# A change to a kernel

A Trainium2 kernel in raw Bass. Each change is traced through the code before it is run; then its result is given, and at the end why.

## The inputs

From the reference program:

~~~python
D_MODEL = 2048
BATCH = 1
SEQ = 256
DEPTH = 2
DEC_BATCH = 8
DEC_SEQ = 1
PAST_LEN = 2048
PAGE_SIZE = 128
MIX_WIDTH = D_MODEL
N_MEM = 256
MEM_HEADS = 4
MEM_HEAD_DIM = 128
MEM_WIDTH = MEM_HEADS * MEM_HEAD_DIM
TOK_WIDTH = MIX_WIDTH - MEM_WIDTH
FOX_HEAD_DIM = 128
FOX_HEADS = TOK_WIDTH // FOX_HEAD_DIM
RWKV_HEAD_DIM = 64
RWKV_HEADS = TOK_WIDTH // RWKV_HEAD_DIM
DECAY_LORA = 96
ICLR_LORA = 96
SHIFT_DIM = 3 * TOK_WIDTH + DECAY_LORA + ICLR_LORA
FOX_IN = 3 * TOK_WIDTH + FOX_HEADS + MEM_WIDTH + MIX_WIDTH
RWKV_IN = SHIFT_DIM + MEM_WIDTH + MIX_WIDTH
FOX_SPLITS = (TOK_WIDTH, 2 * TOK_WIDTH, 3 * TOK_WIDTH, 3 * TOK_WIDTH + FOX_HEADS, 3 * TOK_WIDTH + FOX_HEADS + MEM_WIDTH)
RWKV_SPLITS = (SHIFT_DIM, SHIFT_DIM + MEM_WIDTH)
SHIFT_SPLITS = (TOK_WIDTH, 2 * TOK_WIDTH, 3 * TOK_WIDTH, 3 * TOK_WIDTH + DECAY_LORA)
N_FOX_LAYERS = (DEPTH + 1) // 2
N_RWKV_LAYERS = DEPTH // 2
Q_BLOCK = 128
RMS_EPS = 1e-6
GN_EPS = 64e-5
NEG_INF = -1e30
~~~

The reference program's inputs, by name, type and shape:

~~~text
x_prompt: float32 [1, 256, 2048]
x_sample: float32 [8, 1, 2048]
cache_fox_k: float32 [1, 160, 128, 12, 128]
cache_fox_v: float32 [1, 160, 128, 12, 128]
cache_fox_logf: float32 [1, 160, 128, 12]
cache_mem_k: float32 [2, 8, 256, 4, 128]
cache_mem_v: float32 [2, 8, 256, 4, 128]
state_rwkv_wkv: float32 [1, 8, 24, 64, 64]
state_rwkv_shift: float32 [1, 8, 1, 4800]
page_table: int32 [8, 16]
mem_prompt: float32 [1, 256, 2048]
g_pre: float32 [2, 2048]
g_post: float32 [2, 2048]
g_mem: float32 [2, 2048]
w_mem: float32 [2, 2048, 1024]
w_o: float32 [2, 2048, 2048]
fox_w_in: float32 [1, 2048, 7180]
fox_b_f: float32 [1, 12]
rwkv_w_in: float32 [1, 2048, 7360]
rwkv_mu: float32 [1, 4800]
rwkv_w0: float32 [1, 1536]
rwkv_w_w2: float32 [1, 96, 1536]
rwkv_a0: float32 [1, 1536]
rwkv_w_a2: float32 [1, 96, 1536]
rwkv_k_k: float32 [1, 1536]
rwkv_k_a: float32 [1, 1536]
rwkv_r_k: float32 [1, 1536]
rwkv_ln_w: float32 [1, 1536]
rwkv_ln_b: float32 [1, 1536]
~~~

## The kernel

This version passes the check below. Parts that the changes do not touch are left out, as marked.

~~~python
from contextlib import ExitStack
import numpy as np
import concourse.bass as bass
from concourse import mybir
F32 = mybir.dt.float32
I32 = mybir.dt.int32
ALU = mybir.AluOpType
ACT = mybir.ActivationFunctionType
AX = mybir.AxisListType
P = 128
D = 2048
KT = D // P
NPR = 256
NS = 8
T = NPR + NS
NT = NPR // P
FH = 12
# ... lines 18 to 22 left out
LORA = 96
SHT = 38
U = 256
# ... lines 26 to 33 left out
AR = 11930
SCALE = 128.0 ** -0.5
EXPM = float(np.exp(-0.5))
RMS_EPS = 1e-6
# ... lines 38 to 40 left out
C_ID, C_ONE, C_BO, C_TRI, C_CAUS = 0, 128, 384, 512, 640
C_I64 = 768
C_REV = C_I64 + 64
C_N = C_REV + 128
# ... lines 45 to 70 left out
UNITS = [("wq", n, "q", 2 * n) for n in range(6)] + [("wqm0", n, "qm", 2 * n) for n in range(2)]
# ... lines 72 to 76 left out
    for name, unit, kind in (("wkv", 2 * n, "k"), ("wkv", 2 * n + 1, "v")):
# ... lines 78 to 100 left out
M_WO0 = 2 * len(UNITS)
UNITS += [("wo0", n, "wo", 2 * n) for n in range(8)]
M_OF = {(u[2], u[3] + t): 2 * n + t for n, u in enumerate(UNITS) for t in range(2)}
M_LORA, M_QM1, M_RKV, M_G1, M_WO1 = 88, 90, 94, 130, 146
U_LORA, U_QM1, U_G1, U_WO1 = 44, 46, 48, 56
# ... lines 106 to 108 left out
STREAMS = (0, 1, 2, 3, MS, 4, 5, 6, 7)
# ... lines 110 to 122 left out
CST = [sum(NCH[:n]) for n in range(N_STREAMS + 1)]
# ... lines 124 to 126 left out
        at_ = KST[n_ - 1] + 4 + 2 * c_ if c_ < 3 else KST[n_] + c_ - 3
        SPREAD_AT.setdefault(at_, []).append((n_, c_))
# ... lines 129 to 135 stand in the diff
for n_ in range(N_STREAMS):
    V_COPIES.append(c_)
# ... lines 138 to 151 left out
def trunk_step(nc, I, O):
    ctx = ExitStack()
    with ctx:
        def sb(name, shape, dt=F32):
            return ctx.enter_context(nc.sbuf_tensor(name, shape, dt))
        sems = {}
        def sem(name):
            if name not in sems:
                sems[name] = ctx.enter_context(nc.semaphore(name))
            return sems[name]
        xT = sb("xT", [P, KT, T])
        qT = xT
        hT = sb("hT", [P, KT, T])
        oT = sb("oT", [P, KT, T])
        gT = sb("gT", [P, KT, T])
        wring = sb("wring", [P, 2, KT * U])
        kvr = sb("kvr", [P, 2 * (RUNIT + VUNIT)])
        cst = sb("cst", [P, C_N])
# ... lines 170 to 178 left out
        arena = sb("arena", [P, AR])
        class Region:
            def __init__(self, ap, size):
                self.ap, self.size, self.at = ap, size, 0
            def take(self, *shape, parts=P):
                n = int(np.prod(shape))
                a = self.ap[0:parts, self.at:self.at + n]
                self.at += n
                assert self.at <= self.size, (self.at, self.size)
                if len(shape) == 1:
                    return a
                names = "abcd"[:len(shape)]
                return a.rearrange(f"p ({' '.join(names)}) -> p {' '.join(names)}",
                                   **{x: s for x, s in zip(names, shape)})
        psum = ctx.enter_context(nc.psum_tensor("psum", [P, 8, 512], F32))
        A, B, Wp, Y = (psum[:, n, :] for n in (2, 3, 4, 7))
# ... lines 195 to 203 left out
        ones = cst[:, C_ONE:C_ONE + P]
# ... lines 205 to 212 left out
        r0 = Region(arena, AR)
        DS = r0.take(NS * PAGES * FH)
        qb = r0.take(2, FH * P)
# ... lines 216 to 221 stand in the diff
        ov = r0.take(4 * P)
        dm = r0.take(2, NPR, parts=FH)
        dT = r0.take(NPR, parts=FH)
        fpT = r0.take(T, parts=FH)
        ftmp = r0.take(T, parts=FH)
        frow = r0.take(NT, FH)
        rs = r0.take(T)
# ... lines 229 to 234 left out
        m12 = r0.take(1)
        dg = r0.take(32)
        ps = r0.take(32)
        rdenM = r0.take(NS, MH)
        o1M = r0.take(NS, MH)
# ... lines 240 to 251 stand in the diff
        qT1 = r1.take(MH, T)
        wlT = r1.take(2, T)
# ... lines 254 to 256 left out
        sx = r1.take(3, T)
# ... lines 258 to 279 left out
        shout = r1.take(SHT, 1 + NS)
        S1, Ps1, mx1, dg1, ps1, mb1, rden1 = (r1.take(8) for _ in range(7))
# ... lines 282 to 287 stand in the diff
        Pp1 = rg.take(2, NPR)
        PT1 = rg.take(2, NPR)
        rg1 = Region(gflat, KT * T)
# ... lines 291 to 298 left out
        yT = rg1.take(T)
# ... lines 300 to 308 left out
        gpre = lambda l: gvec[:, 0, l, :]
        gpost = lambda l: gvec[:, 1, l, :]
# ... lines 311 to 317 left out
            def do(self, ins):
                self.n += 1
                ins.then_inc(self.s, 1)
                self.eng.wait_ge(self.s, val(self.i, self.per, self.n))
# ... lines 322 to 327 left out
        near = nc.dram_tensor("near", (4, 8, BLK * BLK), F32, kind="Internal").ap()
        solvedU = nc.dram_tensor("solved_u", (4, 8, BLK * BLK), F32, kind="Internal").ap()
        solvedT = nc.dram_tensor("solved_t", (4, 8, BLK * BLK), F32, kind="Internal").ap()
# ... lines 331 to 337 stand in the diff
                dst = wring[:, slot, :]
                if isinstance(index, int):
# ... lines 340 to 343 left out
            def units(arr, count, m0):
                with sp.Fori(0, count // 2) as i:
                    for j in range(2):
                        index = sp.snap(i * 2 + j)
                        sp.wait_ge(sem("p_done"), val(i, 4, m0 + 2 * j - 2))
                        unit(arr, index, j)
            for u, (name, index, kind, first) in enumerate(UNITS):
                if u >= 2:
                    sp.wait_ge(sem("p_done"), 2 * u - 2)
                unit(I[name], index, u % 2, "w0_full")
                if u == 1:
                    sp.dma_start(gflat[:, 0:KT * NMEM], I["memT"].rearrange("p k t -> p (k t)")).then_inc(sem("mem_in"), 16)
                    sp.dma_start(bf[:, :], I["bf"]).then_inc(sem("vec_in2"), 16)
                    sp.dma_start(muL[:, :], I["muL"]).then_inc(sem("vec_in2"), 16)
                    sp.dma_start(lnv[:, :, :].rearrange("p a b -> p (a b)"), I["lnv"]).then_inc(sem("vec_in2"), 16)
                    sp.dma_start(shL[:, :, :], I["shL"]).then_inc(sem("vec_in2"), 16)
                if (kind, first) == ("k", 0):
                    sp.wait_ge(sem("p_done"), M_OF["m0", 7] + 1)
                    sp.dma_start(gflat[:, 0:KT * NMEM], I["memT"].rearrange("p k t -> p (k t)")).then_inc(sem("mem_in2"), 16)
                if (kind, first) == ("wo", 2):
# ... lines 364 to 366 left out
                    sp.dma_start(xT[:, :, :], I["xT"]).then_inc(sem("x_in2"), 16)
            sp.wait_ge(sem("p_done"), M_LORA - 2)
            unit(I["wl"], 0, 0)
            sp.wait_ge(sem("p_done"), M_LORA)
            unit(I["wl"], 1, 1)
            sp.wait_ge(sem("p_done"), M_LORA + 1)
            unit(I["wqm1"], 0, 0)
            sp.wait_ge(sem("p_done"), M_LORA + 2)
# ... lines 375 to 383 left out
            sp.wait_ge(sem("p_done"), M_QM1 + 4)
# ... lines 385 to 405 left out
                    sp.wait_ge(sem("p_done"), M_RKV + 3 * (o + 2))
# ... lines 407 to 412 left out
        def _(pool):
# ... lines 414 to 458 left out
        def _(pe):
            mm = nc.tensor.matmul
            def tile(m, rhs, n):
                u, t, slot = m // 2, m % 2, m // 2 % 2
                if t == 0:
                    pe.wait_ge(sem(f"w0_full{slot}"), 16 * (u // 2 + 1))
                w = wring[:, slot, :].rearrange("p (k n) -> p k n", k=KT)
                pe.wait_ge(sem("p_free"), m + 1)
# ... lines 467 to 472 stand in the diff
                    w = wring[:, j, 0:KT * tiles * width].rearrange("p (k n) -> p k n", k=KT)
                    for t in range(tiles):
                        m = m0 + j * tiles + t
                        pe.wait_ge(sem("p_free"), val(i, 2 * tiles, m + 1))
                        for k in range(KT):
                            last = mm(psum[0:width, m % 2, 0:n], w[:, k, t * width:(t + 1) * width], rhs[:, k, 0:n],
                                      start=(k == 0), stop=(k == KT - 1))
                        last.then_inc(sem("p_done"), 1)
            def sum_squares(o, buf, n):
                for k in range(KT):
                    if k % 4 == 0:
                        pe.wait_ge(sem("n_sq"), 4 * o + k // 4 + 1)
                    last = mm(A[:, 0:n], ones, buf[:, k, 0:n], start=(k == 0), stop=(k == KT - 1))
                last.then_inc(sem("n_ss"), 1)
# ... lines 487 to 508 left out
            def weigh(o, values, causal, PTw):
# ... lines 510 to 514 left out
                mm(Y[:, q0:NPR], values[:, 0, :], PTw[:, 0, q0:NPR], start=True, stop=False)
                mm(Y[:, q0:NPR], values[:, 1, :], PTw[:, 1, q0:NPR], start=False, stop=True).then_inc(sem("at_y"), 1)
            def forget(n):
                if n == 0:
# ... lines 519 to 535 stand in the diff
                for t in range(NT):
                    last = nc.tensor.transpose(B[:, t * P:(t + 1) * P], mvT[:, h, t * P:(t + 1) * P], ident)
                last.then_inc(sem("mr_t"), 1)
            def value_rows(n):
                pe.wait_ge(sem("p_free"), M_OF["v", 2 * n + 1] + 1 + 2)
                pe.wait_ge(sem(B_FREE["vr", n][0]), B_FREE["vr", n][1])
# ... lines 542 to 546 left out
            def self_scores():
# ... lines 548 to 550 left out
                mm(Y[:, FH * NS:2 * FH * NS], cst[0:FH, C_ONE:C_ONE + P], fd.rearrange("p h s -> p (h s)"),
                   start=True, stop=True).then_inc(sem("self_y"), 1)
            def step(name, *at):
                if name == "unit":
                    _, _, kind, first = UNITS[at[0]]
# ... lines 556 to 562 stand in the diff
                elif name == "f":
                    forget(at[0])
                elif name == "mr":
                    memory_rows(*at)
                elif name == "vr":
                    value_rows(at[0])
                elif name == "self":
                    self_scores()
                elif name == "S":
                    h = at[0] - MH
                    if h < 0:
                        if at[0] == 0:
                            pe.wait_ge(sem("p_free"), M_OF["m0", 3] + 1 + 2)
                            pe.wait_ge(sem("lf_d"), 3)
                        scores(at[0], kmT[:, at[0], :], qT[:, FH + at[0], 0:NPR], False)
                    else:
                        pe.wait_ge(sem("p_free"), M_OF["k", h // 2 * 2 + 1] + 1 + 2)
                        scores(at[0], kvp[:, h % 2, 0:NPR], qT[:, h, 0:NPR], True)
                elif name == "T":
                    pe.wait_ge(sem(B_FREE["T", at[0]][0]), B_FREE["T", at[0]][1])
                    turn_weights(at[0], at[0] >= MH, Pp)
# ... lines 584 to 590 stand in the diff
                        pe.wait_ge(sem("vr_out"), (at[0] - MH) // 2 + 1)
                        weigh(at[0], vrow[:, at[0] % 2, :, :], True, PT)
            def spread_queries(n, c):
                x, nth = STREAMS[n], CST[n] + c
                pe.wait_ge(sem("qb_c"), nth)
                if nth == 0:
                    pe.wait_ge(sem("lf_d"), 3)
                if x == MS and c == 0:
                    pe.wait_ge(sem("p_free"), M_OF["qm", 3] + 1 + 2)
# ... lines 600 to 603 left out
            def largest(n):
# ... lines 605 to 607 left out
                nc.tensor.transpose(A[0:nh, 0:P], mx[:, 0:nh], ident).then_inc(sem("sm_mt"), 1)
            def spread_largest(n):
                nh = 32 if STREAMS[n] == MS else FH
                pe.wait_ge(sem("sm_dg"), n + 1)
                mm(A[:, 256:256 + nh], cst[0:nh, C_ONE:C_ONE + P], dg[0:nh, 0:nh], start=True, stop=True).then_inc(sem("sm_mb"), 1)
            def denominators(n):
                nh = 32 if STREAMS[n] == MS else FH
                pe.wait_ge(sem("sm_ps"), n + 1)
                mm(A[:, 256:256 + nh], ones, ps[:, 0:nh], start=True, stop=True).then_inc(sem("sm_den"), 1)
# ... lines 617 to 645 left out
            def memory_samples():
                with pe.Fori(0, NS // 2) as i:
                    for j in range(2):
                        pe.wait_ge(sem("ms_qd"), val(i, 2, j + 1))
                        mm(Wp, ones, qd1, start=True, stop=True).then_inc(sem("ms_qb"), 1)
                        pe.wait_ge(sem("ms_mx"), val(i, 2, j + 1))
                        nc.tensor.transpose(B[0:MH, 0:P], mx1[:, 0:MH], ident).then_inc(sem("ms_mt"), 1)
# ... lines 653 to 656 left out
                        mm(A[:, 256:256 + MH], ones, ps1[:, 0:MH], start=True, stop=True).then_inc(sem("ms_den"), 1)
                        pe.wait_ge(sem(f"v_full{j}"), val(i, 16, 16 * (NK // VRING + 1)))
                        for g in range(2):
                            for h in range(MH):
                                last = mm(Y[:, h:h + 1], vring[:, j, g * 512 + h * P:g * 512 + (h + 1) * P],
                                          Ps1[:, g * MH + h:g * MH + h + 1],
                                          start=(g == 0 and h == 0), stop=(g == 1), skip_group_check=True)
# ... lines 664 to 672 stand in the diff
                    pe.wait_ge(sem("pt_in"), 48)
                    for h in range(FH):
                        last = mm((Wp, Xp, Vp)[h // 4][:, h % 4 * P:(h % 4 + 1) * P], LF[:, h:PAGE_W:FH], cst[:, C_REV:C_REV + P],
                                  start=True, stop=True)
                    last.then_inc(sem("lf_t"), 1)
                if u == 4:
                    pe.wait_ge(sem("lf_fs"), 1)
                    for c in range(3):
                        out, cols = (Wp, Xp, Vp)[c], slice(c * 512, (c + 1) * 512)
                        mm(out, cst[:, C_TRI:C_TRI + P], lfT[:, cols], start=True, stop=False)
                        mm(out, ones, Fs[:, cols], start=False, stop=True).then_inc(sem("d_t"), 1)
            pe.wait_ge(sem("p_free"), M_OF["q", 11] + 1 + 2)
            for c in range(FH // 4):
                spread_queries(0, c)
            for slot in range(SLOTS):
# ... lines 688 to 699 left out
                for x in SLOT_STEPS[slot]:
                    step(*x)
                for x in SPREAD_AT.get(slot, ()):
                    spread_queries(*x)
            turn_outputs(*V_ENDS[SLOTS])
# ... lines 705 to 714 stand in the diff
                o = MH + FH + h
                if h == 0:
# ... lines 717 to 721 left out
            def turn_of(o):
# ... lines 723 to 725 left out
                def project_part(n):
# ... lines 727 to 731 left out
                    if n % 4 == 0:
                        pe.wait_ge(sem("p_free"), m + 1)
# ... lines 734 to 736 left out
                    if n % 4 == 3:
                        last.then_inc(sem("p_done"), 1)
# ... lines 739 to 796 left out
                def level_d(n):
# ... lines 798 to 802 left out
                    for q in range(4):
                        x, at0, W = X[:, q // 2, :], (q % 2) * 256, Wsb[:, q * P:(q + 1) * P]
                        if n == 0:
                            U = TU16[:, q, P:2 * P]
# ... lines 807 to 908 left out
            with pe.Fori(0, 4) as i:
                project(i, U_G1, M_G1, hT, T)
# ... lines 911 to 917 stand in the diff
            act.dma_start(wfb, I["wf"]).then_inc(sem("wf_in"), 16)
            act.sem_inc(sem("p_free"), 2)
            def tile_out(i, per, m, dst, n, func=ACT.Copy, scale=1.0, width=P, then=None):
                act.wait_ge(sem("p_done"), val(i, per, m + 1))
                ac(dst, psum[0:width, m % 2, 0:n], func, scale=scale).then_inc(sem("p_free"), 1)
            def dyn(buf, i, k):
                return buf[:, bass.ds(i + k, 1), :].rearrange("p a t -> p (a t)")
# ... lines 925 to 930 stand in the diff
                    act.wait_ge(sem("stored_mem"), 32)
                    act.wait_ge(sem("mr_t"), MH)
                act.wait_ge(sem("p_done"), m + 1)
                ac(kmT[:, n, :] if n < MH else mvT[:, n - MH, :], psum[:, m % 2, 0:NMEM], ACT.Copy).then_inc(sem("p_free"), 1)
                if n == 2 * MH - 1:
                    act.wait_ge(sem("p_free"), m + 1 + 2)
                    act.dma_start(O["mk"][layer], kmT[:, :, :].rearrange("p h t -> p (h t)")).then_inc(sem("stored_mem"), 16)
                    act.dma_start(O["mv"][layer], mvT.rearrange("p h t -> p (h t)")).then_inc(sem("stored_mem"), 16)
            def kv_tile(kind, m, n):
# ... lines 940 to 945 left out
                act.wait_ge(sem("p_done"), m + 1)
                ac(kvp[:, b, :], psum[:, m % 2, 0:T], ACT.Copy)
                ac((kS, vS)[kind == "v"][:, n, :], psum[:, m % 2, NPR:T], ACT.Copy).then_inc(sem("p_free"), 1)
                if j == 1:
                    act.wait_ge(sem("p_free"), m + 1 + 2)
# ... lines 951 to 959 left out
            def turned(o, causal, PTw):
                act.wait_ge(sem("at_t"), o + 1)
                act.wait_ge(sem("at_y"), o)
                if causal:
                    ac(PTw[:, 0, :], B[:, 0:NPR], ACT.Copy)
                    ac(PTw[:, 1, P:NPR], B[:, NPR + P:2 * NPR], ACT.Copy).then_inc(sem("at_pt"), 1)
                else:
                    ac(PTw[:, :, :].rearrange("p a t -> p (a t)"), B[:, :], ACT.Copy).then_inc(sem("at_pt"), 1)
            def weighed(o, dst):
                act.wait_ge(sem("at_y"), o + 1)
                ac(dst, Y[:, 0:NPR], ACT.Copy).then_inc(sem("at_o"), 1)
            def step(name, *at):
                if name == "unit":
                    _, _, kind, first = UNITS[at[0]]
                    for t in range(2):
                        m, n = 2 * at[0] + t, first + t
                        if kind in ("m0", "m1"):
                            memory_tile(int(kind[1]), m, n)
                        elif kind in ("k", "v"):
                            kv_tile(kind, m, n)
                        elif kind == "g":
                            if n == 0:
                                act.wait_ge(sem("p_done"), M_MEM1 + 1)
                            tile_out(None, 1, m, gT[:, n, :], T, func=ACT.Silu)
# ... lines 984 to 1001 stand in the diff
                    if layer:
                        act.wait_ge(sem("at_y"), MH)
                    ac(vmr[:, :, h, :], B[:, 0:NPR].rearrange("p (t n) -> p t n", t=NT), ACT.Copy).then_inc(sem("mr_out"), 1)
                elif name == "vr":
                    act.wait_ge(sem("vr_t"), at[0] + 1)
                    act.wait_ge(sem("at_y"), MH + 2 * at[0] if at[0] else 0)
                    ac(vrow, B.rearrange("p (h t n) -> p h t n", h=2, t=NT), ACT.Copy).then_inc(sem("vr_out"), 1)
                elif name == "S":
                    exponents(at[0], at[0] >= MH, Pp, nm, rsum)
                elif name == "T":
                    turned(at[0], at[0] >= MH, PT)
                elif name == "O":
                    weighed(at[0], oT[:, at[0] - MH if at[0] >= MH else FH + at[0], 0:NPR])
            def queries_out(n, c):
                x, nth = STREAMS[n], CST[n] + c
                act.wait_ge(sem("qb_t"), nth + 1)
# ... lines 1018 to 1023 left out
                ac(qb[:, n % 2, c % 3 * 512:(c % 3 + 1) * 512], Wp, ACT.Copy).then_inc(sem("qb_c"), 1)
            def keys_exponents(n):
# ... lines 1026 to 1028 left out
                if STREAMS[n] == MS:
                    ac(PM[:, 0:64], SM.rearrange("p t c -> p (t c)"), ACT.Exp).then_inc(sem("sm_e"), 1)
# ... lines 1031 to 1056 left out
            for u in range(6):
# ... lines 1058 to 1060 left out
                if u == 2:
                    act.wait_ge(sem("lf_t"), 1)
                    act.wait_ge(sem("n_ss"), 2)
# ... lines 1064 to 1066 left out
                if u == 4:
                    for c in range(3):
                        act.wait_ge(sem("d_t"), c + 1)
                        ac(DS.rearrange("p (n h) -> p h n", h=FH)[:, 4 * c:4 * c + 4, :],
                           (Wp, Xp, Vp)[c].rearrange("p (h n) -> p h n", h=4), ACT.Copy).then_inc(sem("lf_d"), 1)
            for c in range(FH // 4):
                queries_out(0, c)
            nth = 0
            for slot in range(SLOTS + 1):
# ... lines 1076 to 1086 left out
                for x in SPREAD_AT.get(slot, ()):
                    queries_out(*x)
            act.wait_ge(sem("mg_in"), 1)
            ac(e1, e1, ACT.Exp)
# ... lines 1091 to 1101 stand in the diff
            act.wait_ge(sem("lr_s"), 1)
            ac(wlT[0:LORA, 0, :], sx[0:LORA, 0, :], ACT.Tanh)
            ac(wlT[0:LORA, 1, :], sx[0:LORA, 1, :], ACT.Copy).then_inc(sem("lr_out"), 1)
# ... lines 1105 to 1112 left out
            def turn_of(o):
# ... lines 1114 to 1121 left out
                def projected(t):
# ... lines 1123 to 1129 left out
                    act.wait_ge(sem("p_done"), m + 1)
                    ac(pb[:, t, 1:T + 1], psum[:, m % 2, 0:T], ACT.Copy)
                    ac(shout[:, 3 * (o + 2) + t, :], psum[:, m % 2, NPR - 1:T], ACT.Copy)
                    ac(pm[:, t, :], psum[:, m % 2, 0:T], ACT.Copy, scale=om[:, b, t:t + 1]).then_inc(sem("p_free"), 1)
# ... lines 1134 to 1172 left out
                if prepare:
# ... lines 1174 to 1178 left out
                    ac(lw[:, NPR:T], lw[:, NPR:T], ACT.Exp, scale=-EXPM).then_inc(sem("ex_out"), 1)
# ... lines 1180 to 1194 left out
                if prepare:
                    act.wait_ge(sem("ss_out"), o + 2)
                    act.dma_start(O["ws"][o + 1], s0[:, a, :]).then_inc(sem(f"pair_stored{a}"), 16)
                if solve:
                    act.wait_ge(sem("st_out"), o + 1)
                    act.dma_start(O["wp"][o], ST).then_inc(sem("pair_stored_p"), 16)
# ... lines 1201 to 1203 left out
            act.dma_start(O["sh"], shout[:, :, :].rearrange("p a b -> p (a b)")).then_inc(sem("stored_sh"), 16)
            act.wait_ge(sem("pair_done"), RP)
            with act.Fori(0, 4) as i:
# ... lines 1207 to 1219 stand in the diff
                act.wait_ge(sem(f"pair_stored{j}"), 16 * RP // 2)
            act.wait_ge(sem("pair_stored_p"), 16 * RP)
        @block.vector
        def _(dve):
            v_ = nc.vector
            tt, ts, stt = v_.tensor_tensor, v_.tensor_scalar, v_.scalar_tensor_tensor
# ... lines 1226 to 1231 stand in the diff
                dve.wait_ge(sem("n_ss"), o + 1)
                ts(buf[:, 0:n], A[:, 0:n], 1.0 / D, RMS_EPS, ALU.mult, ALU.add).then_inc(sem("n_ms"), 1)
                dve.wait_ge(sem("n_rt"), o + 1)
                ch.do(v_.reciprocal(buf[:, 0:n], buf[:, 0:n]))
            def scaled_rows(dst, src, n, g, buf):
# ... lines 1237 to 1242 stand in the diff
                for t in range(NT):
                    nk = P * (t + 1) if causal else NMEM
                    last = v_.tensor_reduce(nm_[:, t:t + 1], Xp[:, t * NPR:t * NPR + nk], AX.X, ALU.max, negate=True)
                last.then_inc(sem("at_m"), 1)
            def weights(o, causal, Pw, rsum_, rinv_):
                dve.wait_ge(sem("at_e"), o + 1)
                ch.do(v_.reciprocal(rinv_, rsum_))
                for t in range(NT):
                    nk = P * (t + 1) if causal else NMEM
                    last = ts(Pw[:, t, 0:nk], Pw[:, t, 0:nk], rinv_[:, t:t + 1], None, ALU.mult)
                last.then_inc(sem("at_p"), 1)
            def decays_of(o):
# ... lines 1255 to 1261 stand in the diff
                ts(dm[:, 1, :], dT, sel, -1.0, ALU.mult, ALU.mult).then_inc(sem("at_in"), 1)
# ... lines 1263 to 1278 stand in the diff
                    weights(at[0], at[0] >= MH, Pp, rsum, rinv)
                    if at[0] >= MH:
                        decays_of(at[0] + 1)
                elif name == "dm":
                    decays_of(at[0])
                elif name == "mn":
                    dve.wait_ge(sem("mem_in2"), 16)
# ... lines 1286 to 1292 stand in the diff
                    dve.wait_ge(sem("self_y"), 1)
                    v_.tensor_copy(selfS.rearrange("p h s -> p (h s)"), Y[:, 0:FH * NS])
                    v_.tensor_copy(fS.rearrange("p h s -> p (h s)"), Y[:, FH * NS:2 * FH * NS]).then_inc(sem("self_out"), 1)
                elif name == "gp":
                    c = at[0]
                    dve.wait_ge(sem("p_free"), M_OF["g", 4 * c + 3] + 1 + 2)
                    dve.wait_ge(sem("at_o"), MH + FH)
                    tt(gT[:, 4 * c:4 * c + 4, 0:NPR], oT[:, 4 * c:4 * c + 4, 0:NPR], gT[:, 4 * c:4 * c + 4, 0:NPR],
                       ALU.mult).then_inc(sem("gp_out"), 1)
# ... lines 1302 to 1377 left out
            def memory_samples():
                with dve.Fori(0, NS // 2) as i:
                    ch.enter(i, 2 * 3)
                    for j in range(2):
                        s = i * 2 + (NPR + j)
                        q = qT1[:, :, bass.ds(s, 1)]
                        tt(qd1.rearrange("p (h n) -> p h n", h=MH), ident.unsqueeze(1).to_broadcast([P, MH, P]),
                           q.to_broadcast([P, MH, P]), ALU.mult).then_inc(sem("ms_qd"), 1)
# ... lines 1386 to 1397 left out
                        ts(dg1[0:MH, 0:MH], ident[0:MH, 0:MH], m121[0:MH, 0:1], None, ALU.mult).then_inc(sem("ms_dg"), 1)
# ... lines 1399 to 1401 left out
                        tt(s3, s3, mb1[:, 0:MH].unsqueeze(1).to_broadcast([P, 2, MH]), ALU.subtract).then_inc(sem("ms_sub"), 1)
                        dve.wait_ge(sem("ms_e"), val(i, 2, j + 1))
                        v_.tensor_reduce(ps1[:, 0:MH], Ps1.rearrange("p (g h) -> p h g", h=MH), AX.X, ALU.add).then_inc(sem("ms_ps"), 1)
# ... lines 1405 to 1410 left out
            def gated(n, samples):
                dve.wait_ge(sem("ms_free"), samples + 2)
                dve.wait_ge(sem("p_free"), n)
# ... lines 1414 to 1438 stand in the diff
            v_.memset(Ps[:, :, PAGES * FH:], 0.0)
            ch.do(v_.memset(starts, 1.0))
            ch.do(v_.memset(starts.rearrange("p (n g) -> p n g", g=PAGES)[:, :, 0:1], 0.0))
            inverse_root(1, NMEM, rsm)
# ... lines 1443 to 1445 left out
            tt(Fs, Fs, lfT, ALU.subtract).then_inc(sem("lf_fs"), 1)
            for slot in range(SLOTS):
# ... lines 1448 to 1460 left out
                for x in SLOT_STEPS[slot]:
                    step(*x)
            merge()
# ... lines 1464 to 1473 stand in the diff
                p_ = p_[0:rows_, :]
                cur = p_[:, 1:T + 1]
                tt(df[0:rows_, 0:NPR], p_[:, 0:NPR], cur[:, 0:NPR], ALU.subtract)
                ch.do(tt(df[0:rows_, NPR:T], prev, cur[:, NPR:T], ALU.subtract))
                ch.do(stt(sx[0:rows_, x, :], df[0:rows_, :], mu, cur, ALU.mult, ALU.add))
                return v_.tensor_copy(dst, p_[:, NPR:T + 1])
            dve.wait_ge(sem("p_free"), M_LORA + 2 + 2)
# ... lines 1481 to 1485 left out
            dve.wait_ge(sem("p_free"), M_QM1 + 4 + 2)
# ... lines 1487 to 1491 left out
            def turn_of(o):
# ... lines 1493 to 1513 left out
                    dve.wait_ge(sem("p_free"), M_RKV + 3 * (o + 1) + 3 + 2)
# ... lines 1515 to 1610 left out
                if solve:
                    dve.wait_ge(sem("y_y"), 2 * o + 1)
                    stt(S0p, Xp[:, 256:256 + P], sc4[:, b, 1:2], blockones, ALU.mult, ALU.mult).then_inc(sem("st_in"), 1)
                if prepare:
                    dve.wait_ge(sem("z_y"), 3 * (o + 1) + 1)
                    ch.do(tt(zt, x3(A), bs(bb), ALU.mult))
                    dve.sem_inc(sem("z_used"), 1)
# ... lines 1618 to 1620 left out
                    dve.sem_inc(sem("z_used"), 1)
                    tt(s3, s3, zt, ALU.add).then_inc(sem("ss_out"), 1)
# ... lines 1623 to 1627 left out
                    v_.tensor_reduce(ys[:, a, :], x3(Z[:, 1, :]), AX.X, ALU.add).then_inc(sem("prepared"), 1)
                if solve:
# ... lines 1630 to 1632 left out
                    v_.tensor_copy(yT[:, NPR:T], ys[:, b, :]).then_inc(sem("gn_in"), 1)
                    dve.wait_ge(sem("pair_stored_p"), 16 * o)
                    dve.wait_ge(sem("st_in"), o + 1)
                    ch.do(tt(ST, S0p, Xp[:, 256 + P:512], ALU.add))
                    stt(ST, ST, sc4[:, b, 3:4], blockones, ALU.mult, ALU.mult).then_inc(sem("st_out"), 1)
            dve.wait_ge(sem("masks_in"), 16)
# ... lines 1639 to 1645 stand in the diff
    import concourse.bacc as bacc
    from concourse.bass_utils import run_bass_kernel_spmd as run
    x = {k: np.asarray(v) for k, v in inputs.items()}
    def tiles(a):
# ... lines 1650 to 1657 left out
    A_["xT"] = tiles(np.concatenate([x["x_prompt"][0], x["x_sample"][:, 0]], 0).T)
# ... lines 1659 to 1666 left out
    at = 3 * tw + FH
# ... lines 1668 to 1673 left out
    at = 3 * tw + 2 * LORA
# ... lines 1675 to 1701 left out
    arrays, I, O = {}, {}, {}
    for n, a in A_.items():
        a = np.ascontiguousarray(a)
        arrays["in_" + n] = a
        I[n] = nc.dram_tensor("in_" + n, a.shape, mybir.dt.from_np(a.dtype), kind="ExternalInput").ap()
    for n, shape in _OUTS.items():
        O[n] = nc.dram_tensor("out_" + n, shape, F32, kind="ExternalOutput").ap()
# ... lines 1709 to 1726 left out
~~~

## The check

Each version is built for the chip and then run in the instruction-level simulator with its race detector on. The run must end, and the outputs must be finite and agree with the reference within bounds. A version can fail by a data race, a semaphore race, a deadlock, NaN or inf, wrong values, a read of memory that it has not written, or a refusal by the build. The simulator fills memory that was never written with NaN and refuses most reads of bytes that still belong to an earlier tile.

## Change 1, to the kernel above

~~~diff
--- before.py
+++ after.py
@@ -129,7 +129,7 @@
 B_FREE, b_ = {}, None
 for x_ in STEPS0:
     after_ = {"mr": lambda l, h: ("mr_out", l * MH + h + 1), "T": lambda o: ("at_pt", o + 1),
-              "vr": lambda n: ("vr_out", n + 1), "f": lambda n: ("f_row", 1) if n == 1 else None}.get(x_[0])
+              "vr": lambda n: ("vr_out", n + 1), "f": lambda n: ("f_act", 3) if n == 1 else None}.get(x_[0])
     if after_ and after_(*x_[1:]):
         B_FREE[x_], b_ = b_, after_(*x_[1:])
 V_ENDS, V_COPIES, c_ = {}, [], 0
@@ -216,6 +216,7 @@
         S = r0.take(2, PAGES * FH)
         Ps = r0.take(2, PAGES * FH + 24)
         kvp = r0.take(4, T)
+        evict_at = r0.at
         vrow = r0.take(2, NT, P)
         Pp = r0.take(2, NPR)
         PT = r0.take(2, NPR)
@@ -240,12 +241,17 @@
         nm = r0.take(2)
         rsum = r0.take(2)
         rinv = r0.take(2)
+        gsq = r0.take(KT)
         prod = mvT[:, 0, 0:FH * NS].rearrange("p (h s) -> p h s", h=FH)
         fd = ftmp[:, 0:FH * NS].rearrange("p (h s) -> p h s", h=FH)
         fS = mvT[:, 1, 0:FH * NS].rearrange("p (h s) -> p h s", h=FH)
         LF = DS
         lfT, Fs = oflat[:, 0:PAGE_W], oflat[:, PAGE_W:2 * PAGE_W]
         starts = qb[:, 1, :]
+        re = Region(arena[:, evict_at:evict_at + 4 * 512], 4 * 512)
+        sq0 = re.take(2, T)
+        acc0, accg, accx, prx, inv2 = (re.take(T) for _ in range(5))
+        inss, rsx = rs, sq0[:, 0, :]
         rm = Region(qb[:, 1, :], PAGE_W)
         mf, mall, e1, e2, den, num = (rm.take(FH, NS) for _ in range(6))
         r1 = Region(arena, AR)
@@ -282,6 +288,7 @@
         m121 = r1.take(1)
         nm1, rsum1, rinv1 = (r1.take(2) for _ in range(3))
         rs1 = r1.take(T)
+        sq1, acc1 = sx[:, 0:2, :], sx[:, 2, :]
         rg = Region(gflat, KT * T)
         qd1 = rg.take(MH * P)
         qb1 = rg.take(MH * P)
@@ -331,7 +338,8 @@
         block = ctx.enter_context(nc.Block())
         @block.sync
         def _(sp):
-            sp.dma_start(xT[:, :, :], I["xT"]).then_inc(sem("x_in"), 16)
+            for c in range(4):
+                sp.dma_start(xT[:, 4 * c:4 * c + 4, :], I["xT"][:, 4 * c:4 * c + 4, :]).then_inc(sem(f"x_in{c}"), 16)
             sp.dma_start(cst[:, :], I["consts"]).then_inc(sem("const_in"), 16)
             sp.dma_start(gvec[:, :, :, :].rearrange("p a l k -> p (a l k)"), I["gvec"]).then_inc(sem("vec_in"), 16)
             def unit(arr, index, slot, full="w_full"):
@@ -467,6 +475,30 @@
                 for k in range(KT):
                     last = mm(psum[:, m % 2, 0:n], w[:, k, t * P:(t + 1) * P], rhs[:, k, 0:n], start=(k == 0), stop=(k == KT - 1))
                 last.then_inc(sem("p_done"), 1)
+            def norm_tile(m, after, n):
+                u, t, slot = m // 2, m % 2, m // 2 % 2
+                if t == 0:
+                    pe.wait_ge(sem(f"w0_full{slot}"), 16 * (u // 2 + 1))
+                w = wring[:, slot, :].rearrange("p (k n) -> p k n", k=KT)
+                pe.wait_ge(sem("p_free"), m + 1)
+                for k in range(KT):
+                    if k % 4 == 0:
+                        pe.wait_ge(sem("h_out"), after + k // 4 + 1)
+                    last = mm(psum[:, m % 2, 0:n], w[:, k, t * P:(t + 1) * P], hT[:, k, 0:n], start=(k == 0), stop=(k == KT - 1))
+                last.then_inc(sem("p_done"), 1)
+            def lora_tiles(after):
+                for t in range(2):
+                    pe.wait_ge(sem(f"w_full{t}"), 16)
+                    pe.wait_ge(sem("p_free"), M_LORA + t + 1)
+                for k in range(KT):
+                    if k % 4 == 0:
+                        pe.wait_ge(sem("h_out"), after + k // 4 + 1)
+                    for t in range(2):
+                        m = M_LORA + t
+                        w = wring[:, t, 0:KT * LORA].rearrange("p (k n) -> p k n", k=KT)
+                        last = mm(psum[0:LORA, m % 2, 0:T], w[:, k, :], hT[:, k, :], start=(k == 0), stop=(k == KT - 1))
+                        if k == KT - 1:
+                            last.then_inc(sem("p_done"), 1)
             def project(i, base_u, m0, rhs, n, width=P, tiles=2, srcs=None):
                 for j in range(2):
                     pe.wait_ge(sem(f"w_full{j}"), val(i, 16, 16 * ((base_u - U_LORA) // 2 + 1)))
@@ -519,17 +551,17 @@
                     pe.wait_ge(sem("wf_in"), 16)
                     for k in range(KT):
                         last = mm(Y[0:FH, 0:T], wfb[:, k, :], hT[:, k, :], start=(k == 0), stop=(k == KT - 1))
-                    last.then_inc(sem("f_y"), 1)
+                    last.then_inc(sem("f_mm"), 1)
                 elif n == 1:
-                    pe.wait_ge(sem("f_out"), 1)
+                    pe.wait_ge(sem("f_vec"), 2)
                     for t in range(NT):
                         last = nc.tensor.transpose(B[:, t * FH:(t + 1) * FH], fpT[:, t * P:(t + 1) * P], ident[0:FH, 0:FH])
-                    last.then_inc(sem("f_t"), 1)
+                    last.then_inc(sem("f_mm"), 1)
                 else:
-                    pe.wait_ge(sem("f_row"), 1)
+                    pe.wait_ge(sem("f_act"), 3)
                     mm(Y[0:FH, 0:P], frow[:, 0, :], cst[:, C_TRI:C_TRI + P], start=True, stop=False)
                     mm(Y[0:FH, 0:P], frow[:, 1, :], ones, start=False, stop=True)
-                    mm(Y[0:FH, P:2 * P], frow[:, 1, :], cst[:, C_TRI:C_TRI + P], start=True, stop=True).then_inc(sem("d_y"), 1)
+                    mm(Y[0:FH, P:2 * P], frow[:, 1, :], cst[:, C_TRI:C_TRI + P], start=True, stop=True).then_inc(sem("f_mm"), 1)
             def memory_rows(layer, h):
                 pe.wait_ge(sem("p_free"), M_OF[f"m{layer}", MH + h] + 1 + 2)
                 pe.wait_ge(sem(B_FREE["mr", layer, h][0]), B_FREE["mr", layer, h][1])
@@ -556,7 +588,7 @@
                     for t in range(2):
                         if kind in ("m0", "m1"):
                             if t == 0:
-                                pe.wait_ge(sem("n_out"), 2 if kind == "m0" else 3)
+                                pe.wait_ge(sem("n_out"), 1 if kind == "m0" else 2)
                             tile(2 * at[0] + t, memv, NMEM)
                         else:
                             tile(2 * at[0] + t, hT, T)
@@ -584,7 +616,7 @@
                 elif name == "O":
                     if at[0] < MH:
                         if at[0] == 0:
-                            pe.wait_ge(sem("d_out"), 1)
+                            pe.wait_ge(sem("f_act"), 4)
                             pe.wait_ge(sem("mr_out"), MH)
                         weigh(at[0], vmr[:, :, at[0], :], False, PT)
                     else:
@@ -664,9 +696,12 @@
                         last.then_inc(sem("ms_pv"), 1)
             pe.wait_ge(sem("const_in"), 16)
             sum_squares(0, hT, T)
-            pe.wait_ge(sem("n_out"), 1)
             for u in range(6):
-                step("unit", u)
+                if u == 0:
+                    norm_tile(0, 0, T)
+                    tile(1, hT, T)
+                else:
+                    step("unit", u)
                 if u == 1:
                     sum_squares(1, oT, NMEM)
                 if u == 2:
@@ -705,10 +740,10 @@
             pe.wait_ge(sem("u_out"), 1)
             for m in range(M_WO0, M_WO0 + 16):
                 tile(m, gT, T)
-            sum_squares(2, hT, T)
-            sum_squares(3, hT, T)
-            pe.wait_ge(sem("n_out"), 5)
-            project(None, U_LORA, M_LORA, hT, T, width=LORA, tiles=1)
+            for n, (out, total) in enumerate(((A, acc0), (B, accg), (Wp, accx))):
+                pe.wait_ge(sem("n_acc"), n + 1)
+                mm(out[:, 0:T], ones, total, start=True, stop=True).then_inc(sem("n_ss"), 1)
+            lora_tiles(4)
             project(None, U_QM1, M_QM1, hT, T)
             pe.wait_ge(sem("p_free"), M_QM1 + 4 + 2)
             for h in range(MH):
@@ -911,7 +946,8 @@
             pe.wait_ge(sem("u_out"), 2)
             with pe.Fori(0, 4) as i:
                 project(i, U_WO1, M_WO1, gT, T)
-            sum_squares(4, hT, T)
+            pe.wait_ge(sem("n_acc"), 4)
+            mm(A[:, 0:T], ones, acc1, start=True, stop=True).then_inc(sem("n_ss"), 1)
         @block.scalar
         def _(act):
             ac = nc.scalar.activation
@@ -925,6 +961,13 @@
             def root(o, buf):
                 act.wait_ge(sem("n_ms"), o + 1)
                 ac(buf, buf, ACT.Sqrt).then_inc(sem("n_rt"), 1)
+            def output_tile(layer, m, n):
+                sq, nth = (sq0, sq1)[layer], 16 * layer + n
+                act.wait_ge(sem("p_done"), m + 1)
+                ac(oT[:, n, :], psum[:, m % 2, 0:T], ACT.Copy, scale=gpost(layer)[:, n:n + 1])
+                if n >= 2:
+                    act.wait_ge(sem("sq_used"), nth - 1)
+                ac(sq[:, n % 2, :], psum[:, m % 2, 0:T], ACT.Square).then_inc(sem("p_free"), 1)
             def memory_tile(layer, m, n):
                 if layer and n == 0:
                     act.wait_ge(sem("at_s"), MH)
@@ -984,18 +1027,18 @@
                         else:
                             tile_out(None, 1, m, qT[:, n if kind == "q" else FH + n, :], T, scale=SCALE)
                 elif name == "f" and at[0] == 0:
-                    act.wait_ge(sem("f_abs"), 1)
-                    ac(ftmp, ftmp, ACT.Exp, scale=-1.0).then_inc(sem("f_e"), 1)
-                    act.wait_ge(sem("f_e"), 1)
-                    ac(ftmp, ftmp, ACT.Ln, bias=1.0).then_inc(sem("f_ln"), 1)
-                    act.wait_ge(sem("f_out"), 1)
+                    act.wait_ge(sem("f_vec"), 1)
+                    ac(ftmp, ftmp, ACT.Exp, scale=-1.0).then_inc(sem("f_act"), 1)
+                    act.wait_ge(sem("f_act"), 1)
+                    ac(ftmp, ftmp, ACT.Ln, bias=1.0).then_inc(sem("f_act"), 1)
+                    act.wait_ge(sem("f_vec"), 2)
                     act.dma_start(O["lf"], fpT).then_inc(sem("stored_lf"), 16)
                 elif name == "f" and at[0] == 1:
-                    act.wait_ge(sem("f_t"), 1)
-                    ac(frow.rearrange("p t h -> p (t h)"), B[:, 0:NT * FH], ACT.Copy).then_inc(sem("f_row"), 1)
+                    act.wait_ge(sem("f_mm"), 2)
+                    ac(frow.rearrange("p t h -> p (t h)"), B[:, 0:NT * FH], ACT.Copy).then_inc(sem("f_act"), 1)
                 elif name == "f":
-                    act.wait_ge(sem("d_y"), 1)
-                    ac(dT, Y[0:FH, 0:NPR], ACT.Copy).then_inc(sem("d_out"), 1)
+                    act.wait_ge(sem("f_mm"), 3)
+                    ac(dT, Y[0:FH, 0:NPR], ACT.Copy).then_inc(sem("f_act"), 1)
                 elif name == "mr":
                     layer, h = at
                     act.wait_ge(sem("mr_t"), layer * MH + h + 1)
@@ -1091,11 +1134,13 @@
             ac(e2, e2, ACT.Exp).then_inc(sem("mg_e"), 1)
             act.wait_ge(sem("u_out"), 1)
             for n in range(16):
-                tile_out(None, 1, M_WO0 + n, oT[:, n, :], T)
-            root(2, rs)
+                output_tile(0, M_WO0 + n, n)
+            act.wait_ge(sem("n_ms"), 3)
+            ac(rsx, inv2, ACT.Sqrt).then_inc(sem("n_rt"), 1)
+            act.wait_ge(sem("n_ms"), 4)
+            ac(inv2, inv2, ACT.Sqrt).then_inc(sem("n_rt"), 1)
             act.wait_ge(sem("stored_kv"), 32 * FH // 2)
             act.wait_ge(sem("stored_mem"), 64)
-            root(3, rs)
             act.wait_ge(sem("lr_free"), 1)
             for t in range(2):
                 tile_out(None, 2, M_LORA + t, pb[0:LORA, t, 1:T + 1], T, width=LORA)
@@ -1207,13 +1252,14 @@
                 for t in range(4):
                     tile_out(i, 4, M_G1 + t, dyn(gT, i * 4, t), T, func=ACT.Silu)
             act.wait_ge(sem("u_out"), 2)
-            with act.Fori(0, 4) as i:
-                for t in range(4):
-                    tile_out(i, 4, M_WO1 + t, dyn(oT, i * 4, t), T)
+            for n in range(16):
+                output_tile(1, M_WO1 + n, n)
             root(4, rs1)
-            act.wait_ge(sem("x_out"), 2)
-            act.dma_start(O["yT"], xT[:, :, :].rearrange("p k t -> p (k t)")).then_inc(sem("stored_y"), 16)
-            act.wait_ge(sem("stored_y"), 16)
+            for c in range(4):
+                act.wait_ge(sem("x_out"), c + 1)
+                act.dma_start(O["yT"][:, 4 * c * T:(4 * c + 4) * T], xT[:, 4 * c:4 * c + 4, :].rearrange("p k t -> p (k t)"))\
+                    .then_inc(sem("stored_y"), 16)
+            act.wait_ge(sem("stored_y"), 64)
             act.wait_ge(sem("stored_lf"), 16)
             act.wait_ge(sem("stored_sh"), 16)
             for j in range(2):
@@ -1226,6 +1272,8 @@
             ch = Chain(dve, "dve_step")
             def squares(o, dst, src, n):
                 for c in range(4):
+                    if o == 0:
+                        dve.wait_ge(sem(f"x_in{c}"), 16)
                     tt(dst[:, 4 * c:4 * c + 4, 0:n], src[:, 4 * c:4 * c + 4, 0:n], src[:, 4 * c:4 * c + 4, 0:n],
                        ALU.mult).then_inc(sem("n_sq"), 1)
             def inverse_root(o, n, buf):
@@ -1237,6 +1285,10 @@
                 for k in range(KT):
                     last = stt(dst[:, k, 0:n], src[:, k, 0:n], g[:, k:k + 1], buf[:, 0:n], ALU.mult, ALU.mult)
                 last.then_inc(sem("n_out"), 1)
+            def input_rows(c, g, buf):
+                for k in range(4 * c, 4 * c + 4):
+                    last = stt(hT[:, k, :], xT[:, k, :], g[:, k:k + 1], buf, ALU.mult, ALU.mult)
+                last.then_inc(sem("h_out"), 1)
             def largest_score(o, causal, nm_):
                 dve.wait_ge(sem("at_s"), o + 1)
                 dve.wait_ge(sem("at_e"), o)
@@ -1255,7 +1307,7 @@
                 h = o - MH
                 if h >= FH:
                     return
-                dve.wait_ge(sem("d_out"), 1)
+                dve.wait_ge(sem("f_act"), 4)
                 dve.wait_ge(sem("at_s"), o if h else 0)
                 sel = ident[0:FH, h:h + 1]
                 ts(dm[:, 0, :], dT, sel, None, ALU.mult)
@@ -1263,16 +1315,16 @@
             def step(name, *at):
                 if name == "f" and at[0] == 0:
                     dve.wait_ge(sem("vec_in2"), 64)
-                    dve.wait_ge(sem("f_y"), 1)
+                    dve.wait_ge(sem("f_mm"), 1)
                     ch.do(ts(fpT, Y[0:FH, 0:T], bf[:, 0:1], None, ALU.add))
                     ch.do(ts(ftmp, fpT, -1.0, None, ALU.mult))
-                    tt(ftmp, ftmp, fpT, ALU.max).then_inc(sem("f_abs"), 1)
+                    tt(ftmp, ftmp, fpT, ALU.max).then_inc(sem("f_vec"), 1)
                     ch.do(ts(fpT, fpT, 0.0, None, ALU.min))
-                    dve.wait_ge(sem("f_ln"), 1)
-                    tt(fpT, fpT, ftmp, ALU.subtract).then_inc(sem("f_out"), 1)
-                    dve.wait_ge(sem("f_out"), 1)
+                    dve.wait_ge(sem("f_act"), 2)
+                    tt(fpT, fpT, ftmp, ALU.subtract).then_inc(sem("f_vec"), 1)
+                    dve.wait_ge(sem("f_vec"), 2)
                     tt(fd, ident[0:FH, 0:FH].unsqueeze(2).to_broadcast([FH, FH, NS]),
-                       fpT[:, NPR:T].unsqueeze(1).to_broadcast([FH, FH, NS]), ALU.mult).then_inc(sem("fd_out"), 1)
+                       fpT[:, NPR:T].unsqueeze(1).to_broadcast([FH, FH, NS]), ALU.mult).then_inc(sem("f_vec"), 1)
                 elif name == "S":
                     largest_score(at[0], at[0] >= MH, nm)
                 elif name == "T":
@@ -1286,7 +1338,7 @@
                     scaled_rows(memv, memv, NMEM, gmem(1), rsm)
                 elif name == "self":
                     dve.wait_ge(sem("p_free"), M_OF["v", FH - 1] + 1 + 2)
-                    dve.wait_ge(sem("fd_out"), 1)
+                    dve.wait_ge(sem("f_vec"), 3)
                     dve.wait_ge(sem("mr_t"), 2 * MH)
                     dve.wait_ge(sem("stored_mem"), 64)
                     tt(prod, qT[:, 0:FH, NPR:T], kS, ALU.mult).then_inc(sem("self_p"), 1)
@@ -1414,25 +1466,43 @@
                 for c in range(4):
                     last = tt(gT[:, 4 * c:4 * c + 4, :], oT[:, 4 * c:4 * c + 4, :], gT[:, 4 * c:4 * c + 4, :], ALU.mult)
                 last.then_inc(sem("u_out"), 1)
-            def residual(o, n, layer, buf):
-                dve.wait_ge(sem("p_free"), n)
-                squares(o, hT, oT, T)
-                inverse_root(o, T, buf)
-                g = gpost(layer)
-                for k in range(KT):
-                    last = stt(oT[:, k, :], oT[:, k, :], g[:, k:k + 1], buf, ALU.mult, ALU.mult)
-                ch.do(last)
-                for c in range(4):
-                    last = tt(xT[:, 4 * c:4 * c + 4, :], xT[:, 4 * c:4 * c + 4, :], oT[:, 4 * c:4 * c + 4, :], ALU.add)
-                ch.do(last)
-                dve.sem_inc(sem("n_out"), 1)
-                dve.sem_inc(sem("x_out"), 1)
+            def output_sums(layer, n):
+                nth = 16 * layer + n
+                dve.wait_ge(sem("p_free"), (M_WO0, M_WO1)[layer] + n + 1 + 2)
+                s, total = (sq0, sq1)[layer][:, n % 2, :], (acc0, acc1)[layer]
+                last = v_.tensor_copy(total, s) if n == 0 else tt(total, total, s, ALU.add)
+                if layer:
+                    last.then_inc(sem("sq_used"), 1)
+                    dve.wait_ge(sem("sq_used"), nth + 1)
+                    return
+                if n == 15:
+                    last.then_inc(sem("n_acc"), 1)
+                g = gsq[:, n:n + 1]
+                last = ts(accg, s, g, None, ALU.mult) if n == 0 else stt(accg, s, g, accg, ALU.mult, ALU.add)
+                last.then_inc(sem("sq_used"), 1)
+                dve.wait_ge(sem("sq_used"), nth + 1)
+                if n == 15:
+                    dve.sem_inc(sem("n_acc"), 1)
+                if n == 0:
+                    ch.do(tt(accx, xT[:, n, :], oT[:, n, :], ALU.mult))
+                else:
+                    ch.do(tt(prx, xT[:, n, :], oT[:, n, :], ALU.mult))
+                    last = tt(accx, accx, prx, ALU.add)
+                    if n == 15:
+                        last.then_inc(sem("n_acc"), 1)
+            def residual(c, buf):
+                rows4 = slice(4 * c, 4 * c + 4)
+                ch.do(tt(oT[:, rows4, :], oT[:, rows4, :], buf.unsqueeze(1).to_broadcast([P, 4, T]), ALU.mult))
+                return tt(xT[:, rows4, :], xT[:, rows4, :], oT[:, rows4, :], ALU.add)
             dve.sem_inc(sem("ms_free"), 2)
-            dve.wait_ge(sem("x_in"), 16)
             squares(0, hT, xT, T)
             inverse_root(0, T, rs)
             dve.wait_ge(sem("vec_in"), 16)
-            scaled_rows(hT, xT, T, gpre(0), rs)
+            for c in range(4):
+                input_rows(c, gpre(0), rs)
+            dve.wait_ge(sem("h_out"), 4)
+            v_.tensor_copy(inss, A[:, 0:T])
+            tt(gsq, gpost(0), gpost(0), ALU.mult)
             dve.wait_ge(sem("mem_in"), 16)
             squares(1, oT, memv, NMEM)
             v_.memset(PM[:, 64:96], 0.0)
@@ -1464,10 +1534,26 @@
             dve.wait_ge(sem("gp_out"), 4)
             tt(gT[:, :, NPR:T], oT[:, :, NPR:T], gT[:, :, NPR:T], ALU.mult).then_inc(sem("u_out"), 1)
             dve.wait_ge(sem("x_in2"), 16)
-            residual(2, M_WO0 + 16 + 2, 0, rs)
-            squares(3, hT, xT, T)
-            inverse_root(3, T, rs)
-            scaled_rows(hT, xT, T, gpre(1), rs)
+            for n in range(16):
+                output_sums(0, n)
+            dve.wait_ge(sem("n_ss"), 3)
+            ch.do(ts(inv2, A[:, 0:T], 1.0 / D, RMS_EPS, ALU.mult, ALU.add))
+            v_.reciprocal(inv2, inv2).then_inc(sem("n_ms"), 1)
+            dve.wait_ge(sem("n_ms"), 3)
+            dve.wait_ge(sem("n_ss"), 5)
+            ch.do(tt(prx, inv2, B[:, 0:T], ALU.mult))
+            ch.do(tt(prx, prx, inss, ALU.add))
+            dve.wait_ge(sem("n_rt"), 3)
+            ch.do(tt(accx, rsx, Wp[:, 0:T], ALU.mult))
+            ch.do(stt(prx, accx, 2.0, prx, ALU.mult, ALU.add))
+            ch.do(ts(prx, prx, 0.0, 1.0 / D, ALU.max, ALU.mult))
+            ch.do(ts(inv2, prx, RMS_EPS, None, ALU.add))
+            v_.reciprocal(inv2, inv2).then_inc(sem("n_ms"), 1)
+            for c in range(4):
+                ch.do(residual(c, rsx))
+                if c == 0:
+                    dve.wait_ge(sem("n_rt"), 4)
+                input_rows(c, gpre(1), inv2)
             ch.do(v_.memset(pb[:, :, 0:1], 0.0))
             dve.sem_inc(sem("lr_free"), 1)
             def shift(x, rows_, p_, prev, mu, dst):
@@ -1639,7 +1725,15 @@
             for o in range(-1, RP + 1):
                 turn_of(o)
             gated(M_G1 + 16 + 2, NS)
-            residual(4, M_WO1 + 16 + 2, 1, rs1)
+            for n in range(16):
+                output_sums(1, n)
+            dve.sem_inc(sem("n_acc"), 1)
+            dve.wait_ge(sem("n_ss"), 6)
+            ts(rs1, A[:, 0:T], 1.0 / D, RMS_EPS, ALU.mult, ALU.add).then_inc(sem("n_ms"), 1)
+            dve.wait_ge(sem("n_rt"), 5)
+            ch.do(v_.reciprocal(rs1, rs1))
+            for c in range(4):
+                residual(c, rs1).then_inc(sem("x_out"), 1)
 _OUTS = {"yT": (P, KT * T), "mk": (2, P, MH * NMEM), "mv": (2, P, MH * NMEM), "fk": (P, FH * T), "fv": (P, FH * T),
          "lf": (FH, T), "sh": (P, SHT * 9), "wp": (RP, P, P), "ws": (RP, P, NS * 64)}
 def kernel(**inputs):
~~~

### Trace

1. Hunks in order.
 - `B_FREE` entry for f1 becomes `f_act` 3.
 - Arena: `evict_at`, `gsq`, the region `re` (`sq0`, `acc0`, `accg`, `accx`, `prx`, `inv2`), and the aliases `inss`=`rs`, `rsx`=`sq0[:,0]`, `sq1`/`acc1` in `sx`.
 - SP: xT loaded in four DMAs on `x_in0..3`.
 - PE: `norm_tile`, `lora_tiles`, f semaphores renamed, `n_out` waits now 1 and 2, three totals into A, B, Wp, and one for layer 1.
 - ACT: `output_tile`, two roots moved before the stored waits, yT stored in four pieces.
 - DVE: `input_rows` on `h_out`, `output_sums`, new `residual`, algebraic second norm.

2. Forget gate. `f_vec` is 1 at the max, 2 at the subtract, 3 at `fd`. `f_act` is Exp 1, Ln 2, frow 3, dT 4. `f_mm` is 1, 2, 3. Can one value stand for another? The subtract waits `f_act` 2; frow waits `f_mm` 2, which needs `f_vec` 2; dT waits `f_mm` 3, which needs `f_act` 3. Each increment follows the previous one causally. The f1 use of B is freed at `f_act` 3, its frow copy.

3. First norm. `squares(0)` waits `x_in{c}` before each four rows, each on its own semaphore. After `n_ss` 1, `input_rows` overwrites hT in four steps, `h_out` 1..4. `norm_tile` waits 1 at k=0, 3 at k=8, 4 at k=12. ACT's write of qT, which is xT, waits `p_done` 1, hence `h_out` 4, hence every xT read. `tile(1)` follows on PE.

4. `inss` is `rs`. DVE waits `h_out` 4, so the readers of rs are finished, then copies A, which holds the sum of x squared. Could PE overwrite A with `sum_squares(1)`? It waits `n_sq` 5, raised by a DVE instruction after the copy; the Trainium skill (VectorE: DVE Perf Modes) says a next op does not start until the pipe empties. `gsq` is a DVE write after `vec_in`, long before its use.

5. `n_out` is now 1 for memory layer 0 and 2 for layer 1, matching the PE waits. The printed wait for 5 is gone. Elided waits on `n_out`, `x_in` or `x_out`, if any, cannot be settled here.

6. Space. `vrow`, `Pp`, `PT`, `ov` are 512 each, 2048 words from `evict_at`. `re` takes 528 + 5×264 = 1848. ACT's first `sq0` write waits `u_out` 1 and `p_done` 73, so earlier PE and DVE uses of those buffers are behind it. kvp lies below `evict_at`. `gsq` adds 64 bytes per partition; the arena total cannot be formed from the printed lines.

7. `output_tile` layer 0. n=0 and 1 write slots 0 and 1; n=2 waits `sq_used` 1, n=9 waits 8, n=15 waits 14. DVE trip n waits `p_free` 72+n+3, raised by the Square, which comes after the oT copy. Deadlock? ACT n needs DVE n-2, which needs only ACT n-2. For layer 1, n=2 waits 17 and n=15 waits 30; both counts match. Both ACT reads of the bank precede `p_free`.

8. DVE accumulators. `total` is updated, then the accg instruction raises `sq_used` and DVE waits it, so both land before the next trip. `prx` is chained before `accx` reads it; the accx write precedes the next trip's sq_used completion. `n_acc` becomes 1 on total, 2 by `sem_inc` after the `sq_used` 16 wait, 3 on accx. PE reads the matching operand after each. Layer 1's `sem_inc` to 4 follows `sq_used` 32.

9. Second norm values. oT is already o·g. A gives Σo², B gives Σg²o², Wp gives Σx·o·g. With r² = `inv2` and r = `rsx`, the code forms r²B + inss + 2r·Wp, clamps, divides by D, adds eps: exactly the mean square of x + r·o·g. Each DVE instruction has at most one PSUM input. `n_ms` 3 precedes ACT's read of inv2, and DVE waits `n_rt` 3 before rewriting it. `n_ms` 4 and `n_rt` 4 guard the in-place root. ACT's rsx write into sq0 slot 0 follows every reader.

10. `residual(c, rsx)` chains the oT product, then the xT sum, before `input_rows(c)` reads xT. `h_out` reaches 5..8; `lora_tiles(4)` waits 5,6,7,8. It needs `p_free` 89 and 90; 2+88 = 90 is available. Banks are 0 and 1, so the interleaved groups do not clear each other's bits (the Trainium skill, PSUM: the zero region is one bank). SP reloads slot 0 at `p_done` 89, after the last slot 0 read.

11. A removed order: `root(3, rs)` came after ACT's `stored_kv` and `stored_mem` waits, so DVE's `n_rt` 4 wait covered them. Now both roots come first. What can DVE write before those stores finish? xT, oT and hT are not their sources; `stored_mem` 64 was already waited in `self`. Next is `memset(pb[:, :, 0:1])`, in r1, while the last stores may read kvp. By sizes kvp covers 5424..6480 if DS is 1536 words. qT1 and wlT end at 1584, but pb's offset is in left-out lines, so an overlap is not shown. All later r1 writes by ACT follow the stored waits, and `shift` follows ACT's `p_free`.

12. Layer 1. `sq1` and `acc1` lie in sx, written after `u_out` 2. `n_ss` 6 pairs with A; `n_ms` 5 and `n_rt` 5 with `root(4, rs1)`; then the reciprocal. ACT unrolled 16 tiles gives the same `p_free` counts as PE's four trips of four. `x_out` 1..4 each release disjoint four-row chunks, and `stored_y` 64 is the full total of four DMAs.

13. All counts and values close on the printed lines. The riskiest new access is DVE's pb memset, freed of the stored waits; no printed line shows it touching kvp. Among the new buffers, the riskiest reuse is `sq0` over vrow and Pp, closed by `act.wait_ge(sem("u_out"), 1)` and `p_done`. The expectation is a pass, with a small remainder for a data race at pb.

Verdict before the run: it passes the check (chance of passing: 77 in 100).

### Result

The version failed with a data race.

~~~text
RaceCondition: Single-core race (core 0)
READ(xT) without proper synchronization with prior op WRITE(xT) that updates x_in2 to 32, but this READ only waited on x_in2 >= 16. The prior op is SDMA packets on HWDGE queue of SP (qSPDynamicHW) engines 0,1,2,3,4,5,6,7,8,9,10,11,12,13,14,15 (#50 on engine 0).
Prior Instruction I-142 :  SP DMACopy wait:S[self_p]>=1 out=[dt.float32@xT_set:[[4224, 128], [1, 4224]]] in=[dt.float32@in_xT_set:[[4224, 128], [1, 4224]]] queue=qSPDynamicHW mode=Copy oob_is_err=True cce_op=AluOpType.bypass single_packet=False ant_dge_precooked=True  update:S[x_in2]+=16
Current Instruction I-13686 : DVE TensorTensor wait:S[sq_used]>=1 out=[dt.float32@arena_set+7536:[[11930, 128], [1, 264]]] in=[dt.float32@xT_set:[[4224, 128], [1, 264]], dt.float32@oT_set:[[4224, 128], [1, 264]]] op=AluOpType.mult  update:S[dve_step]++1
~~~

## Trying a fix

The read is accx's first product, `tt(accx, xT[:, n, :], oT[:, n, :], ALU.mult)`: arena offset 7536 is 6480 + 528 + 2×264. Its guard, `x_in2` at 16, should mean that the reload of xT has landed. But the change names the first load's semaphores `f"x_in{c}"` for c in 0..3, and c = 2 spells `x_in2`. Since `sem(name)` returns one object per name, chunk 2 of the first load supplies 16, and the reload, I-142, raises it to 32. The old wait therefore passes before the reload. Step 3 called each chunk's semaphore its own; it missed this. A repair can separate the two meanings. Renaming the chunk semaphores at both printed uses keeps the four-part load and restores the reload's count, where waiting for 32 would leave one name with two jobs. No other formatted name added by the change collides on the printed lines.

~~~diff
--- before.py
+++ after.py
@@ -340,5 +340,5 @@
         def _(sp):
             for c in range(4):
-                sp.dma_start(xT[:, 4 * c:4 * c + 4, :], I["xT"][:, 4 * c:4 * c + 4, :]).then_inc(sem(f"x_in{c}"), 16)
+                sp.dma_start(xT[:, 4 * c:4 * c + 4, :], I["xT"][:, 4 * c:4 * c + 4, :]).then_inc(sem(f"x_part{c}"), 16)
             sp.dma_start(cst[:, :], I["consts"]).then_inc(sem("const_in"), 16)
             sp.dma_start(gvec[:, :, :, :].rearrange("p a l k -> p (a l k)"), I["gvec"]).then_inc(sem("vec_in"), 16)
@@ -1274,5 +1274,5 @@
                 for c in range(4):
                     if o == 0:
-                        dve.wait_ge(sem(f"x_in{c}"), 16)
+                        dve.wait_ge(sem(f"x_part{c}"), 16)
                     tt(dst[:, 4 * c:4 * c + 4, 0:n], src[:, 4 * c:4 * c + 4, 0:n], src[:, 4 * c:4 * c + 4, 0:n],
                        ALU.mult).then_inc(sem("n_sq"), 1)
~~~

With `x_part0..3` on the first load, only the reload raises `x_in2`, so the wait for 16 again means that all of xT has arrived. Each chunk wait of `squares(0)` still has one DMA behind it. The rename adds one semaphore object and no count changes. What may be hidden behind the first race is the pb memset, no longer behind the `stored_kv` wait, or an access in left-out lines; the printed sizes do not show such an overlap, so a pass is likelier. Chance of passing: 84 in 100.

The patched version passed the check.

The run confirms that the printed collision was the fault and that nothing behind it fails the check, the `pb` memset included; the patched version was not run on a chip. The two renames cure the fault. They restore the order of the read after the reload and give up nothing: the four-part load and the wait for 16 both stay. Neither rename was run without the other. The 6480 in the first try rests on `PAGES`, whose line is left out.

## Why change 1 failed

The deciding rule is in the code: `sem(name)` caches by name, so a formatted name that spells an existing one adds its increments to that semaphore. Before the change the first load raised `x_in` and, on the printed lines, the reload alone raised `x_in2`, so the same wait was sound.

The Trainium skill, DMA: Bandwidth & Descriptors, says that only the completion semaphore orders a DMA's data for a reader. A chip could read `qT` values left in `xT`, since the buffers are one. The hazard is real there, though the reload may often land in time (not run).

The trace in hindsight. Step 3 went wrong: it says "each on its own semaphore" without expanding the f-string against names already in use. The name stood printed in the SP stream and in the unchanged line `dve.wait_ge(sem("x_in2"), 16)` just above the new `output_sums` loop, so the collision could be found before the run.

Steps 8 to 10 followed `accx` and the residual's reads of `xT` but never asked which wait covers its reload. Step 5 mentioned possible elided waits on `x_in` and passed over this visible one. Step 13's "All counts and values close on the printed lines" is false for the same reason. Step 1's "two roots moved before the stored waits" is a slip without effect: `root(2, rs)` already stood before them and only the second root moved, as step 11 has it.

Step 4 leaned on the pipe flush between DVE ops, which the skill says is not a data-visibility fence. No run faults that place. The `pb` memset feared in steps 11 and 13 also stands in the patched version and raised no error there.

To carry over. When a change builds semaphore names in a loop and the helper caches by name, write out every name and search for it elsewhere; for each hit, add up all increments before every existing wait.
